# Hybrid attention and convolution transformer layers with a 32-expert MoE

A Trainium2 kernel in raw Bass, and a series of changes to it. Each change is traced through the code, then its result is given.

The program fills one `Queue` per engine with instructions, and each call such as `act(...)` or `pe.matmuls(...)` counts up its queue's `done` semaphore once, while loads and inserted splits count up signals of their own; a token is a pair of a signal and a count, and `after` lists the tokens to wait for. Weights are loaded by `sp` into a ring of `SLOT`-wide buffers, and `split_ahead` inserts into the `act` and `dve` queues the two-part split of each unit made with `split=True`, so that `pe` can multiply high and low parts. PSUM banks, ring slots and temporaries come from `Pool` objects that hand each buffer on together with the token of its last reader. Generators such as `diff`, `values_and_pool` and `attend` let independent chains be emitted in turns. The MoE tail routes 256 tokens to 32 experts, adds every expert's output into the four `y_acc` banks, and has a conditional section for experts with more than `CAP` tokens.

## The inputs

The reference program's inputs, by name, type and shape:

~~~text
x: float32 [1, 256, 1024]
ln1_g: float32 [1, 1024]
w_in: float32 [1, 1024, 8968]
b_gate: float32 [1, 4, 1024]
b_fgate: float32 [1, 8]
sinks: float32 [1, 8]
conv_w: float32 [1, 31, 512]
conv_b: float32 [1, 512]
conv_ln_g: float32 [1, 512]
conv_ln_b: float32 [1, 512]
w_br: float32 [1, 4, 512, 1024]
w_out: float32 [1, 1024, 1024]
ln2_g: float32 [1, 1024]
w_up: float32 [1, 1024, 5632]
ffn_conv_w: float32 [1, 3, 5632]
ffn_conv_b: float32 [1, 5632]
w_down: float32 [1, 2816, 1024]
rel_bias: float32 [32, 16]
final_g: float32 [1024]
positions_2: int32 [1, 256]
mem_2: float32 [1, 256, 1024]
attn_norm_g_2: float32 [1, 1024]
w_in_2: float32 [1, 1024, 2048]
w_pool_2: float32 [1, 4, 128, 128]
pool_scale_2: float32 [1, 512]
lambda_q1_2: float32 [1, 64]
lambda_k1_2: float32 [1, 64]
lambda_q2_2: float32 [1, 64]
lambda_k2_2: float32 [1, 64]
subln_g_2: float32 [1, 128]
w_out_2: float32 [1, 1024, 1024]
xattn_norm_g_2: float32 [1, 1024]
mem_norm_g_2: float32 [1, 1024]
w_cq_2: float32 [1, 1024, 1024]
w_ckv_2: float32 [1, 1024, 2048]
w_co_2: float32 [1, 1024, 1024]
ffn_norm_g_2: float32 [1, 1024]
w_router_2: float32 [1, 1024, 32]
b_router_2: float32 [1, 32]
w_gu_2: float32 [1, 32, 1024, 2048]
b_gu_2: float32 [1, 32, 2048]
w_down_2: float32 [1, 32, 1024, 1024]
b_down_2: float32 [1, 32, 1024]
final_norm_g_2: float32 [1024]
~~~

## The kernel

This version passes the check below. Parts that the changes do not touch are left out, as marked.

~~~python
import math
from contextlib import ExitStack
import concourse.bass as bass
import numpy as np
from concourse import mybir
F32 = mybir.dt.float32
F32R = mybir.dt.float32r
I32 = mybir.dt.int32
ALU = mybir.AluOpType
ACT = mybir.ActivationFunctionType
AX = mybir.AxisListType
P = 128
S = 256
TT = S // P
D = 1024
KT = D // P
BR = D // 2
BT = BR // P
HD = 64
SWA_H, KV_H = 8, 2
SWA_WINDOW = 128
FOX_H = MOBA_H = 8
CONV_W = 31
D_FF = 2816
FT = D_FF // P
BUCKETS, MAX_DIST = 32, 128
BIAS_H = SWA_H + MOBA_H
EPS1, EPS2 = 1e-6, 1e-5
NEG = -1e30
DIFF_H, DIFF_V = 4, 128
CHUNK = 64
ROT, THETA = 16, 500000.0
LAM_INIT = 0.8 - 0.6 * math.exp(-0.3 * 0)
X_H, X_HD = 4, 256
POOL_W = (2, 4, 8, 16)
NE, TOPK = 32, 4
ALPHA, LIMIT = 1.702, 7.0
CAP = 64
OVER = S * TOPK // (CAP + 1)
TOEP = 384
SIZES = dict(qa=512, ka=128, va=128, ub=1024, qc=512, kc=512, vc=512, fc=8, qd=512, kd=512, vd=512, gz=4 * D)
# ... lines 42 to 45 left out
SLOT = 2048
RING = 4
HIGHS = 2
AREAS = 29480
SMALL = 1848
def shape_constants():
# ... lines 52 to 70 left out
    parts["iota2"] = np.tile(np.arange(CAP), (P, 2))
# ... lines 72 to 98 left out
    def __init__(self, handle):
        self.handle, self.count = handle, 0
def tokens(after):
    if isinstance(after, tuple) and after and isinstance(after[0], Signal):
        return [after]
    return [t for a in after for t in tokens(a)]
class Queue:
    def __init__(self, done):
        self.done, self.items, self.seen = done, [], {}
# ... lines 108 to 114 left out
    def __call__(self, emit, after=()):
        self.done.count += 1
        self.items.append((self.waits(after), emit, self.done.handle, 1))
        return (self.done, self.done.count)
    def matmuls(self, products, after=()):
        for n, (out, lhs, rhs, start, stop, own) in enumerate(products):
            def emit(e, out=out, lhs=lhs, rhs=rhs, start=start, stop=stop):
                return e.matmul(out, lhs, rhs, start=start, stop=stop, skip_group_check=True)
            waits = self.waits([after if n == 0 else (), own])
            last = n == len(products) - 1
            self.items.append((waits, emit, self.done.handle if last else None, 1))
        self.done.count += 1
        return (self.done, self.done.count)
    def transposes(self, pairs, ident, after=()):
        for n, (out, src) in enumerate(pairs):
            def emit(e, out=out, src=src):
                return e.transpose(out, src, ident)
            last = n == len(pairs) - 1
            self.items.append((self.waits(after if n == 0 else ()), emit, self.done.handle if last else None, 1))
        self.done.count += 1
        return (self.done, self.done.count)
    def load(self, signal, transfers, after=()):
        for n, (dst, src) in enumerate(transfers):
            def emit(e, dst=dst, src=src):
                return e.dma_start(dst, src(e) if callable(src) else src)
            self.items.append((self.waits(after if n == 0 else ()), emit, signal.handle, 16))
            signal.count += 16
        return (signal, signal.count)
class Split:
    def __init__(self, hi, lo):
        self.hi, self.lo = hi, lo
    def __getitem__(self, where):
        return Split(self.hi[where], self.lo[where])
# ... lines 148 to 151 left out
    def __init__(self, ap, signal=None):
        self.ap, self.landed, self.free, self.held = ap, signal, [], False
class Pool:
    def __init__(self, buffers):
        self.idle = list(buffers)
    def take(self):
        b = self.idle.pop(0)
        assert not b.held
        b.held = True
        return b
    def release(self, b, readers):
        b.free, b.held = [readers], False
        self.idle.append(b)
# ... lines 165 to 172 left out
def hybrid_moe_program(nc, a, out, const_cols):
    ctx = ExitStack()
    with ctx:
        def sem(name):
            return Signal(ctx.enter_context(nc.semaphore(name)))
        byte_at, f32r_areas = {}, {}
        def sb(name, n, parts=P, dt=F32):
            at = -(-nc.sbuf_base // 32) * 32
            t = ctx.enter_context(nc.sbuf_tensor(name, [parts, n], dt))
            byte_at[t.name], f32r_areas[t.name] = at, []
            return t
        def rounded(ap):
            t, n = ap.tensor, ap.shape[1]
            at = ap.offset % t.shape[1]
            over = nc.alloc_sbuf_tensor_at(f"{t.name}_f32r_{len(f32r_areas[t.name])}", [P, n], F32R,
                                           offset=byte_at[t.name] + 4 * at)
            f32r_areas[t.name].insert(0, (at, n, over))
            return ap
# ... lines 191 to 203 left out
        flag_sb = ctx.enter_context(nc.sbuf_tensor("flag_sb", [P, 32], I32))
        pos_i = ctx.enter_context(nc.sbuf_tensor("pos_i", [P, S], I32))
        bank_t = [ctx.enter_context(nc.psum_tensor(f"bank{i}", [P, 512], F32)) for i in range(8)]
        banks = Pool([Buffer(t) for t in bank_t])
        diag_dram = nc.dram_tensor("diag_dram", (BIAS_H, TOEP), F32).ap()
        def C(name, p0=0, p1=P):
            at, w = const_cols[name]
            return const_sb[p0:p1, at:at + w]
# ... lines 212 to 214 left out
        def fence():
            return [(q.done, q.done.count) for q in (pe, act, dve, pool) if q.done.count]
        def tt(o, x, y, op, after=()):
            return dve(lambda e: e.tensor_tensor(o, x, y, op), after)
        def ts(o, x, s1, op1, s2=None, op2=None, after=()):
            if op2 is None:
                return dve(lambda e: e.tensor_scalar(o, x, s1, None, op1), after)
            return dve(lambda e: e.tensor_scalar(o, x, s1, s2, op1, op2), after)
        def stt(o, x, s, y, op1, op2, after=()):
            return dve(lambda e: e.scalar_tensor_tensor(out=o, in0=x, scalar=s, in1=y, op0=op1, op1=op2), after)
        def af(o, x, f, after=(), **k):
            return act(lambda e: e.activation(o, x, f, **k), after)
        def recip(o, x, after=()):
            return dve(lambda e: e.reciprocal(o, x), after)
        def neg_max(o, x, after=()):
            return dve(lambda e: e.tensor_reduce(o, x, AX.X, ALU.max, negate=True), after)
        def evac(o, x, after, on):
            if on is act:
                return af(o, x, ACT.Copy, after)
            return dve(lambda e: e.tensor_copy(o, x), after)
        free_at = [0]
        def area(n, *dims):
            at = free_at[0]
            free_at[0] += n
            assert free_at[0] <= AREAS, free_at[0]
            return arena[:, at:at + n]
        def tiles(ap, n):
            return ap.rearrange("p (n s) -> p n s", n=n)
        def slot(i):
            return arena[:, AREAS + i * SLOT:AREAS + (i + 1) * SLOT]
        slots = [0]
        def grow(ap, free):
            b = Buffer(rounded(ap), sem(f"slot{slots[0]}_loaded"))
            b.free = free
            slots[0] += 1
            return b
        ring = Pool([grow(slot(i), []) for i in range(RING)])
        highs = Pool([Buffer(rounded(slot(RING + i))) for i in range(HIGHS)])
        h_hi = tiles(rounded(slot(RING + HIGHS)), KT)
        hi_made, lo_made = sem("hi_made"), sem("lo_made")
        ahead, depth = {}, [1]
        def split_ahead(q, made, steps):
            place, got = ahead[q][-depth[0]], []
            for n, (emit, after) in enumerate(steps):
                made.count += 1
                q.items.insert(place + n, ([(s.handle, v) for s, v in tokens(after)], emit, made.handle, 1))
                got.append((made, made.count))
            ahead[q] = [ahead[q][1] + len(steps), len(q.items)]
            return got
        def unit(transfers, split=True):
            b = ring.take()
            b.token = sp.load(b.landed, [(v(b.ap), src) for v, src in transfers], after=b.free)
            if split:
                b.high = highs.take()
                parts = [(f32r(b.high.ap[:, c:c + SLOT // 2]), f32r(b.ap[:, c:c + SLOT // 2]), b.ap[:, c:c + SLOT // 2])
                         for c in (0, SLOT // 2)]
                r = split_ahead(act, hi_made, [(lambda e, hi=hi, full=full: e.activation(hi, full, ACT.Copy),
                                                [b.token, b.high.free]) for hi, _, full in parts])
                b.halves = split_ahead(dve, lo_made, [
                    (lambda e, hi=hi, lo=lo, full=full: e.tensor_tensor(lo, full, hi, ALU.subtract), [b.token, rh])
                    for rh, (hi, lo, full) in zip(r, parts)])
            return b
        def weights_of(u, view):
            return Split(view(f32r(u.high.ap)), view(f32r(u.ap)))
# ... lines 279 to 281 left out
        def split_tile(hi, x, after):
            hi, lo = f32r(hi), f32r(x)
            r = af(hi, x, ACT.Copy, after)
            return tt(lo, x, hi, ALU.subtract, [after, r])
        def both(hi, lo):
            return Split(f32r(hi), f32r(lo))
        def columns(w, c0, n=256):
            return unit([(lambda s: s[:, 0:KT * n].rearrange("p (k n) -> p k n", k=KT),
                          w[:, c0:c0 + n].rearrange("(k p) n -> p k n", p=P))])
        def small_load(name, dst, src, queue=act, after=()):
            return queue.load(sem(name), [(dst, src)], after)
        x = tiles(x_sb[:, :], KT)
        h = tiles(rounded(h_sb[:, :]), KT)
        xin = area(2 * D).rearrange("p (t d) -> p t d", t=TT)
        first_cols = 4 * P
        first_loaded = small_load("first_loaded", const_sb[:, 0:first_cols], a["consts"][:, 0:first_cols], queue=sp)
        x_loaded = small_load("x_loaded", xin, a["x"][0].rearrange("(t p) d -> p t d", p=P), queue=sp)
        rest_loaded = small_load("rest_loaded", const_sb[:, first_cols:], a["consts"][:, first_cols:], queue=sp)
        const_loaded = [first_loaded, rest_loaded]
        rows_in = [
# ... lines 302 to 309 left out
            [("conv_w", a["conv_w"][0], CONV_W * BT)],
        ]
        rows_sb = area(4 * P)
        col_at, rows_loaded = {}, []
        for t, group in enumerate(rows_in):
            r = 0
            s = sem(f"rows{t}_loaded")
            for name, src, n in group:
                flat = src if len(src.shape) == 1 else src.rearrange("a b -> (a b)")
                token = act.load(s, [(rows_sb[r:r + n, t * P:(t + 1) * P], flat.rearrange("(r p) -> r p", p=P))])
                col_at[name] = t * P + r
                r += n
            rows_loaded.append((token, r))
        def col(name, i=0):
            return cols_sb[:, col_at[name] + i:col_at[name] + i + 1]
        sm_at = [0]
        def small(n, p1=P):
            at = sm_at[0]
            sm_at[0] += -(-n // 8) * 8
            assert sm_at[0] <= SMALL
            return small_sb[0:p1, at:at + n]
        relb = small(BIAS_H, BUCKETS + 1)
        relb_ones = dve(lambda e: e.memset(relb, 1.0))
        relb_loaded = small_load("relb_loaded", relb[0:BUCKETS, :], a["rel_bias"], after=relb_ones)
        bfg = small(1, FOX_H)
        bfg_loaded = small_load("bfg_loaded", bfg, a["b_fgate"][0].rearrange("(h o) -> h o", o=1))
        sinks = small(SWA_H)
        sinks_loaded = small_load("sinks_loaded", sinks, a["sinks"][0:1, :].broadcast_to([P, SWA_H]))
        wfc = rounded(small(KT * FOX_H)).rearrange("p (k n) -> p k n", k=KT)
        w_in = a["w_in"][0]
        wfc_loaded = small_load("wfc_loaded", wfc,
                                w_in[:, OFF["fc"]:OFF["fc"] + FOX_H].rearrange("(k p) n -> p k n", p=P))
        lams = small(4 * HD)
        lam_sem = sem("lam_loaded")
        for i, n in enumerate(("lambda_q1_2", "lambda_k1_2", "lambda_q2_2", "lambda_k2_2")):
            lam_loaded = act.load(lam_sem, [(lams[:, i * HD:(i + 1) * HD], a[n][0:1, :].broadcast_to([P, HD]))])
        wrt = small(KT * NE).rearrange("p (k n) -> p k n", k=KT)
        wrt_loaded = small_load("wrt_loaded", wrt, a["w_router_2"][0].rearrange("(k p) n -> p k n", p=P))
        brt = small(NE)
        brt_loaded = small_load("brt_loaded", brt, a["b_router_2"][0:1, :].broadcast_to([P, NE]))
        pos_loaded = small_load("pos_loaded", pos_i[:, :], a["positions_2"][0:1, :].broadcast_to([P, S]))
        def turn(dst, src, ready):
            got = []
            for k in range(0, KT, 2):
                b = banks.take()
                done = pe.transposes([(b.ap[:, j * S + t * P:j * S + (t + 1) * P], src[:, t, (k + j) * P:(k + j + 1) * P])
                                      for j in range(2) for t in range(TT)], ident, after=[ready, first_loaded, b.free])
                got.append(evac(dst[:, k:k + 2, :], b.ap[:, :].rearrange("p (n s) -> p n s", n=2), done,
                                act if k % 4 else dve))
                banks.release(b, got[-1])
            return [got[k // 2] for k in range(KT)]
        eps_col = {}
        def inverse_root(mean, eps, done, dst):
            r = af(dst, mean, ACT.Sqrt, [done, eps_ready], bias=eps_col[eps])
            return recip(dst, dst, r)
        def sqrt_table():
            return af(spare[0:1, 0:1], ones[0:1, 0:1], ACT.Sqrt, first_loaded)
        rstd_free = [()]
        class Norm:
            def __init__(self, src, gain, eps, dst, dst_free=(), hi=None):
                self.src, self.gain, self.eps, self.dst, self.dst_free, self.hi = src, gain, eps, dst, dst_free, hi
                self.bank, self.squared, self.summed = banks.take(), [], 0
            def squares(self, k, n, ready, on=None):
                o, i = self.dst[:, k:k + n, :], self.src[:, k:k + n, :]
                if on is act or (on is None and (k // n) % 2):
# ... lines 375 to 383 left out
            def apply(self, out=None):
# ... lines 385 to 395 left out
                return got
        def rms(src, ready, gain, eps, dst, dst_free=(), hi=None):
            norm = Norm(src, gain, eps, dst, dst_free, hi)
            for k in range(0, KT, 2):
# ... lines 400 to 402 left out
            return norm.apply()
        def project(u, act_in, ready, take, n=2):
            w = weights_of(u, lambda s: s.rearrange("p (k n) -> p k n", k=KT))
            b = banks.take()
            prods = []
            for j in range(n):
                for k in range(KT):
                    prods += thrice(b.ap[:, j * S:(j + 1) * S], w[:, k, j * P:(j + 1) * P], act_in[:, k, :],
                                    k == 0, k == KT - 1, [ready[k], u.halves[2 * k // KT]])
            done = pe.matmuls(prods, after=b.free)
            release_unit(u, done)
            banks.release(b, take(b.ap[:, 0:n * S].rearrange("p (n s) -> p n s", n=n), done))
        def project_tokens(u, act_in, ready, take, n=256):
            w = weights_of(u, lambda s: s.rearrange("p (k n) -> p k n", k=KT))
            b = banks.take()
            done = pe.matmuls([m for t in range(TT) for k in range(KT)
                               for m in thrice(b.ap[:, t * n:(t + 1) * n], act_in[:, k, t * P:(t + 1) * P],
                                               w[:, k, :], k == 0, k == KT - 1, [ready[k], u.halves[2 * k // KT]])],
                              after=b.free)
            release_unit(u, done)
            banks.release(b, take(b.ap[:, 0:TT * n].rearrange("p (t n) -> p t n", t=TT), done))
# ... lines 424 to 460 left out
        fox_l, fox_rt = area(2 * S), area(2 * S)
        def fox_pair(rows, head):
            p0 = 32 * (head // 2)
            return rows[p0:p0 + 2, (head % 2) * S:(head % 2 + 1) * S]
# ... lines 465 to 477 left out
        toep_pool = Pool([Buffer(toep_a[:, i * S:(i + 1) * S], sem(f"toep{i}_loaded")) for i in range(8)])
        def toeplitz(head):
            t = toep_pool.take()
            src = bass.AP(diag_dram.tensor, head * TOEP, [[1, P], [1, S]])
            t.token = pool.load(t.landed, [(t.ap, src)], after=[stored, x_ready, t.free])
            return t
        def forget_gate():
# ... lines 485 to 505 left out
            return pool.load(s, [(fox_pair(fox_l, n)[0:1, :], zz[n:n + 1, :]) for n in range(FOX_H)] +
                             [(fox_pair(fox_rt, n)[1:2, :], ez[n:n + 1, :]) for n in range(FOX_H)],
                             after=[r, r2, one, one2])
        def keep(dst, on, scale=None, also=None):
            def take(src, done):
                if scale is not None:
                    r = af(dst, src, ACT.Copy, [done, cut_at], scale=scale) if on is act else \
                        ts(dst, src, scale, ALU.mult, after=[done, cut_at])
                else:
                    r = evac(dst, src, [done, cut_at], on)
                if also is not None:
                    also.append(r)
                return r
            return take
# ... lines 520 to 552 left out
        PARTS = (slice(0, 256), slice(256, 384))
# ... lines 554 to 572 left out
        neg_ready = ts(neg_sinks, sinks, -1.0, ALU.mult, after=sinks_loaded)
        def attend(e, ready, values, out_ap, out_free):
            b = banks.take()
            done = pe.transposes([(b.ap[:, 0:128], e.ap[:, 256:384]), (b.ap[:, 128:256], e.ap[:, 0:128]),
                                  (b.ap[:, 256:384], e.ap[:, 128:256])], ident, after=[ready, b.free])
            score_pool.release(e, done)
            p = prob_pool.take()
            got = evac(p.ap, b.ap[:, 0:384], [done, p.free, cut_at], act)
            banks.release(b, got)
            yield
            done = pe.matmuls([(out_ap, values(0), p.ap[:, 0:256], True, False, ()),
                               (out_ap[:, 128:256], values(1), p.ap[:, 256:384], False, True, ())],
                              after=[got, out_free])
            prob_pool.release(p, done)
            yield done
# ... lines 588 to 647 left out
        PAD = CONV_W - 1
# ... lines 649 to 657 left out
                def take(src, done):
                    t = tanh_pool.take()
                    r = af(t.ap, src[:, 1, :], ACT.Tanh, [done, t.free, cut_at], scale=0.5)
                    r = stt(glu[:, c, PAD:PAD + S], t.ap, 1.0, src[:, 0, :], ALU.add, ALU.mult, [r, zero])
                    tanh_pool.release(t, r)
                    made["pad"].append(r)
                    return r
# ... lines 665 to 707 left out
                def take(src, done):
                    for j in range(2):
                        r = af(gate[:, 2 * i + j, :], src[:, j, :], ACT.Tanh, [done, half_ready, cut_at],
                               bias=half_b[:, 2 * i + j:2 * i + j + 1], scale=0.5)
                        gate_ready[2 * i + j] = r
                    return r
# ... lines 714 to 766 left out
        for at_n, n in enumerate(order):
# ... lines 768 to 807 left out
            if n != order[-1]:
                next(memory)
        def add_residual(w, src, ready, norm, scale=None):
            got = []
            for i in range(4):
                def take(ps, done):
                    xs = x[:, 2 * i:2 * i + 2, :]
                    if scale is None:
                        r = tt(xs, ps, xs, ALU.add, done)
                    else:
                        r = stt(xs, ps, scale, xs, ALU.mult, ALU.add, done)
                    got.extend([r, r])
                    return r
# ... lines 821 to 865 left out
        convolved = []
        def ff_product(i, t, tv, ready):
            q = th_pool.take()
            r = af(q.ap, tv[:, 0, :], ACT.Tanh, [ready, q.free, ff_start], scale=0.5)
            r = stt(q.ap, q.ap, 1.0, tv[:, 0, :], ALU.add, ALU.mult, r)
            r = tt(ff[:, i, :], q.ap, tv[:, 1, :], ALU.mult, r)
            th_pool.release(q, r)
            uf_pool.release(t, r)
            full, hi, lo = ff[:, i, :], ffs.hi[:, i, :], ffs.lo[:, i, :]
            r = pool(lambda e: e.tensor_copy(hi, full), [r, ff_start])
            ff_ready[i] = pool(lambda e: e.tensor_tensor(lo, full, hi, ALU.subtract), r)
        w_up = a["w_up"][0]
        depth[0] = 2
        for i in range(FT):
            u = unit([(lambda s, j=j: s[:, :].rearrange("p (k n) -> p k n", k=KT)[:, :, j * P:(j + 1) * P],
                       w_up[:, j * D_FF + i * P:j * D_FF + (i + 1) * P].rearrange("(k p) n -> p k n", p=P))
                      for j in range(2)])
            def take(src, done):
                t = uf_pool.take()
                tv = t.ap.rearrange("p (n s) -> p n s", n=2)
                for j in range(2):
                    f = j * FT + i
                    r0 = af(tv[:, j, :], src[:, j, :], ACT.Identity, [done, t.free, ff_start, cols_ready],
                            bias=col("ffn_b", f), scale=col("tap2", f))
                r = r0
                for lag, tap in ((1, "tap1"), (2, "tap0")):
                    for j in range(2):
                        f = j * FT + i
                        r = stt(tv[:, j, lag:S], src[:, j, 0:S - lag], col(tap, f), tv[:, j, lag:S], ALU.mult, ALU.add, r)
                convolved.append((i, t, tv, r))
                return r
            project(u, hs, h_ready, take)
            if i:
                ff_product(*convolved[i - 1])
        ff_product(*convolved[-1])
        depth[0] = 1
        acc = [banks.take() for _ in range(4)]
        w_down = a["w_down"][0]
        for i in range(FT // 2):
            u = unit([(lambda s: s[:, :].rearrange("p (k n) -> p k n", k=2),
                       w_down[i * 256:(i + 1) * 256, :].rearrange("(k p) n -> p k n", p=P))])
            w = weights_of(u, lambda s: s.rearrange("p (k n) -> p k n", k=2))
            prods = []
            for kk in range(2):
                f = 2 * i + kk
# ... lines 911 to 944 left out
        w_in2 = a["w_in_2"][0]
        def rotate(dst, i, ready):
            b = banks.take()
            done = pe.matmuls([(b.ap[:, 0:S], C("rot"), dst[:, i, :], True, True, ready)], after=b.free)
            r1 = tt(dst[:, i, :], dst[:, i, :], cosine, ALU.mult, [done, rot_ready])
            t = rot_tmp.take()
            r2 = tt(t.ap, b.ap[:, 0:S], sine, ALU.mult, [done, rot_ready, t.free])
            banks.release(b, r2)
            r = tt(dst[:, i, :], dst[:, i, :], t.ap, ALU.add, [r1, r2])
            rot_tmp.release(t, r)
            return r
        rot_tmp = Pool([Buffer(arena[:, (4 + i) * S:(5 + i) * S]) for i in range(2)])
        rotated = {"uq": [()] * BT, "uk": [()] * BT}
        for i in range(2):
            project(columns(w_in2, BR + i * 256), hs, h_ready,
                    keep(uq[:, 2 * i:2 * i + 2, :], act, HD ** -0.5, made["uq"]))
            project(columns(w_in2, 2 * BR + i * 256), hs, h_ready,
                    keep(uk[:, 2 * i:2 * i + 2, :], dve, None, made["uk"]))
            if i:
                next(memory)
            for j in range(2 * i, 2 * i + 2):
                rotated["uq"][j] = rotate(uq, j, made["uq"][i])
                rotated["uk"][j] = rotate(uk, j, made["uk"][i])
        def values_and_pool():
            for i in range(2):
                project_tokens(columns(w_in2, 3 * BR + i * 256), h_in, in_ready,
                               keep(uv[:, :, i * 256:(i + 1) * 256], act, None, made["uv"]))
                yield
            for i in range(2):
                project(columns(w_in2, i * 256), h_in, in_ready, keep(up[:, 2 * i:2 * i + 2, :], act, None, made["up"]))
                yield
            yield from pooling()
        h_in, in_ready = hs, h_ready
        mix_ready = [()] * KT
        def pooling():
            M = 16
            two = [arena[:, 6 * S + i * (M + S):6 * S + (i + 1) * (M + S)] for i in range(2)]
            wp = unit([(lambda s: s[:, 0:BT * P].rearrange("p (g n) -> p g n", g=BT),
                        a["w_pool_2"][0].rearrange("g p n -> p g n"))], split=False)
            wpv = wp.ap[:, 0:BT * P].rearrange("p (g n) -> p g n", g=BT)
            zero = [dve(lambda e, t=t: e.memset(t[:, 0:M], 0.0), block2) for t in two]
            b = None
            r = ()
            for g, win in enumerate(POOL_W):
                u = up[:, g, :]
                r = dve(lambda e, u=u: e.tensor_copy(two[0][:, M:M + S], u), [made["up"], zero, r])
                cur = 0
                for i in range(g + 1):
                    s, d = two[cur], two[1 - cur]
                    r = tt(d[:, M:M + S], s[:, M:M + S], s[:, M - 2 ** i:M - 2 ** i + S], ALU.add, r)
                    cur = 1 - cur
                s, d = two[cur], two[1 - cur]
                r = stt(d[:, M:M + S], s[:, M:M + S], 1.0 / win, u, ALU.mult, ALU.subtract, r)
                r = tt(d[:, M:2 * M], s[:, M:2 * M], C("invc")[:, g * M:(g + 1) * M], ALU.mult, r)
                r = tt(d[:, M:2 * M], d[:, M:2 * M], u[:, 0:M], ALU.subtract, r)
                b = banks.take()
                done = pe.matmuls([(b.ap[:, 0:S], wpv[:, g, :], d[:, M:M + S], True, True, ())],
                                  after=[r, b.free, wp.token])
                r = ts(mix[:, g, :], b.ap[:, 0:S], col("pool_scale", g), ALU.mult, after=[done, block2])
                banks.release(b, r)
                mix_ready[g] = split_tile(mix_hi[:, g, :], mix[:, g, :], [r, block2])
                yield
            ring.release(wp, done)
        def diff(heads):
            for head in heads:
                maps = []
                for m in range(2):
# ... lines 1012 to 1017 left out
                    maps.append((e, r, sm, stat))
                (e0, r0, s0, st0), (e1, r1, s1, st1) = maps
                r = ts(s1, s1, lamv[:, 2:3], ALU.mult, after=[r1, lam_ready])
                for i, c in enumerate(PARTS):
                    r = ts(e1.ap[:, c], e1.ap[:, c], s1[:, i:i + 1], ALU.mult, after=r)
                    r = stt(e0.ap[:, c], e0.ap[:, c], s0[:, i:i + 1], e1.ap[:, c], ALU.mult, ALU.subtract, [r, r0])
                stats.release(st0, r)
                stats.release(st1, r)
                score_pool.release(e1, r)
                yield
                ob = banks.take()
                for step in attend(e0, [r, made["uv"]], lambda kb: uv[:, kb, head * P:(head + 1) * P],
                                   ob.ap[:, 0:S], ob.free):
                    if step is None:
                        yield
                    else:
                        done = step
                o = mix[:, BT + head, :]
                r = evac(o, ob.ap[:, 0:S], [done, block2], dve)
                banks.release(ob, r)
                t = rot_tmp.take()
                r2 = af(t.ap, o, ACT.Square, [r, t.free], scale=DIFF_V ** -0.5)
                b = banks.take()
                done = pe.matmuls([(b.ap[:, 0:S], ones, t.ap, True, True, ())], after=[r2, b.free])
# ... lines 1042 to 1116 left out
        x_tok = area(TT * D).rearrange("p (t d) -> p t d", t=TT)
        def turn_back(dst, src, ready):
            got = []
            for t in range(TT):
                for q in range(2):
                    b = banks.take()
                    done = pe.transposes([(b.ap[:, j * P:(j + 1) * P], src[:, 4 * q + j, t * P:(t + 1) * P])
                                          for j in range(4)], ident, after=[ready, b.free])
                    got.append(evac(dst[:, t, q * 512:(q + 1) * 512], b.ap[:, :], [done, moe0], act))
                    banks.release(b, got[-1])
            return got
        htok_ready = turn_back(h_tok, h, h_ready)
        xtok_ready = turn_back(x_tok, x, x_ready)
        def expert_table(n=NE):
            return area(TT * n).rearrange("p (t n) -> p t n", t=TT)
        logit, mask, tmp, tmp2, gates_x, pos_x, shift_x = (expert_table() for _ in range(7))
        top8 = area(TT * 8).rearrange("p (t n) -> p t n", t=TT)
        cnt = area(NE)
        scal = area(16)
        r = tt(logit, b.ap[:, 0:TT * NE].rearrange("p (t n) -> p t n", t=TT),
               brt.rearrange("p (o n) -> p o n", o=1).broadcast_to([P, TT, NE]), ALU.add, [done, brt_loaded, moe0])
        banks.release(b, r)
        for t in range(TT):
            r0 = dve(lambda e, t=t: e.max(top8[:, t, :], logit[:, t, :]), r)
        r = r0
        def spread(columns):
            return columns.broadcast_to([P, TT, NE])
        per_token = scal[:, 0:3 * TT].rearrange("p (n t o) -> p n t o", n=3, o=1)
        left, shift, total = (per_token[:, n, :, :] for n in range(3))
        least = spread(top8[:, :, TOPK - 1:TOPK])
        shifted = tt(shift_x, logit, spread(top8[:, :, 0:1]), ALU.subtract, r)
        ex = af(gates_x, shift_x, ACT.Exp, shifted)
        r = tt(mask, logit, least, ALU.is_gt, r)
        rt = tt(tmp, logit, least, ALU.is_equal, r)
        r = dve(lambda e: e.tensor_reduce(left, mask, AX.X, ALU.add), r)
        r = ts(left, left, -1.0, ALU.mult, float(TOPK), ALU.add, after=r)
        for t in range(TT):
            rt = dve(lambda e, t=t: e.tensor_tensor_scan(tmp2[:, t, :], ones[:, 0:NE], tmp[:, t, :], 0.0, ALU.mult,
                                                         ALU.add), rt)
        r = tt(tmp2, tmp2, spread(left), ALU.is_le, [r, rt])
        r = tt(tmp, tmp2, tmp, ALU.mult, r)
        r = mask_ready = tt(mask, mask, tmp, ALU.add, r)
        r = tt(gates_x, gates_x, mask, ALU.mult, [ex, r])
        r = dve(lambda e: e.tensor_reduce(total, gates_x, AX.X, ALU.add), r)
        r = recip(total, total, r)
        r = tt(gates_x, gates_x, spread(total), ALU.mult, r)
        gates_ready = r
        b = banks.take()
        done = pe.matmuls([(b.ap[:, 0:NE], C("tri"), mask[:, 0, :], True, True, ()),
                           (b.ap[:, NE:2 * NE], C("tri"), mask[:, 1, :], True, False, ()),
                           (b.ap[:, NE:2 * NE], ones, mask[:, 0, :], False, True, ()),
                           (b.ap[:, 2 * NE:3 * NE], ones, mask[:, 0, :], True, False, ()),
                           (b.ap[:, 2 * NE:3 * NE], ones, mask[:, 1, :], False, True, ())],
                          after=[mask_ready, b.free])
        r = stt(pos_x, b.ap[:, 0:TT * NE].rearrange("p (t n) -> p t n", t=TT), 1.0, mask, ALU.add, ALU.mult, done)
        pos_ready = ts(pos_x, pos_x, -1.0, ALU.add, after=r)
        r = evac(cnt, b.ap[:, 2 * NE:3 * NE], done, dve)
        banks.release(b, [r, pos_ready])
        cnt_ready = r
        r = dve(lambda e: e.tensor_reduce(scal[:, 6:7], cnt, AX.X, ALU.max), r)
        flag_ready = ts(flag_sb[:, 0:1], scal[:, 6:7], -float(CAP), ALU.add, 0.0, ALU.max, after=r)
        gates_e = area(S)[0:NE, :]
        b = banks.take()
        done = pe.transposes([(b.ap[0:NE, t * P:(t + 1) * P], gates_x[:, t, :]) for t in range(TT)], ident,
                             after=[gates_ready, b.free])
        ge_ready = evac(gates_e, b.ap[0:NE, 0:S], [done, moe0], dve)
        banks.release(b, ge_ready)
        bgu = area(2 * D)[0:NE, :]
        bdn = area(D)[0:NE, :]
        bgu_loaded = small_load("bgu_loaded", bgu, a["b_gu_2"][0], queue=pool, after=moe0)
        bdn_loaded = small_load("bdn_loaded", bdn, a["b_down_2"][0], queue=pool, after=moe0)
        fg_row = area(D)
        fg_loaded = small_load("fg_loaded", fg_row, a["final_norm_g_2"].rearrange("(o n) -> o n", o=1)
                               .broadcast_to([P, D]), queue=pool, after=moe0)
        y_acc = [banks.take() for _ in range(4)]
        bank_gate, bank_up, bank_down, bank_pick = (banks.take() for _ in range(4))
        w_gu, w_dn = a["w_gu_2"][0], a["w_down_2"][0]
        iota2 = C("iota2")
        xg_p = Pool([Buffer(area(512)) for _ in range(2)])
        sel_p = Pool([Buffer(area(512)) for _ in range(2)])
        seT_p = Pool([Buffer(area(256)) for _ in range(2)])
        glu_p = Pool([Buffer(area(3 * 512)) for _ in range(1)])
        hbT_p = Pool([Buffer(area(512)) for _ in range(1)])
        yb_p = Pool([Buffer(area(512)) for _ in range(2)])
        tbl = area(880)
# ... lines 1202 to 1207 left out
        def expert_weights(src_gu, src_dn):
            gu = [unit([(lambda s: s, src_gu(k))], split=False) for k in range(KT)]
            dn = [unit([(lambda s: s.rearrange("p (k n) -> p k n", k=2), src_dn(k))], split=False) for k in range(KT // 2)]
            return gu, dn
        def pick(pos, gate_of, ready):
            s = sel_p.take()
            sel, selg = s.ap[:, 0:256].rearrange("p (t n) -> p t n", t=TT), s.ap[:, 256:512].rearrange("p (t n) -> p t n", t=TT)
# ... lines 1215 to 1230 left out
            return xg, xg_ready, st, st_ready
        def expert_block(picked, weights, bias_row, bias_ready, between, last=False):
            xg, xg_ready, st, st_ready = picked
            gu, dn = weights
            sides = [(slice(0, CAP), 0), (slice(CAP, 2 * CAP), 512)]
            onehot = bias_row.broadcast_to([NE, CAP])
            prods = [(bk.ap[rows, :], onehot, bgu[:, c + base:c + base + 512], True, False, ())
                     for bk, base in ((bank_gate, 0), (bank_up, D)) for rows, c in sides]
            pe.matmuls(prods, after=[bank_gate.free, bank_up.free, bgu_loaded, bias_ready])
            for k in range(KT):
                lhs = xg.ap[:, k * CAP:(k + 1) * CAP]
                done = pe.matmuls([(bk.ap[rows, :], lhs, gu[k].ap[:, c + base:c + base + 512], False, k == KT - 1, ())
                                   for bk, base in ((bank_gate, 0), (bank_up, D)) for rows, c in sides],
                                  after=[gu[k].token, xg_ready])
                ring.release(gu[k], done)
            xg_p.release(xg, done)
            g = glu_p.take()
            ga, upv, th = (g.ap[:, i * 512:(i + 1) * 512] for i in range(3))
            r = ts(ga, bank_gate.ap[:, :], LIMIT, ALU.min, after=[done, g.free, moe0])
            bank_gate.free = [r]
            rt = af(th, ga, ACT.Tanh, [r, g.free], scale=ALPHA / 2)
            r = ts(upv, bank_up.ap[:, :], LIMIT, ALU.min, -LIMIT, ALU.max, after=[done, g.free])
            bank_up.free = [r]
            r = stt(upv, upv, 1.0, ga, ALU.add, ALU.mult, r)
            r = stt(upv, th, 1.0, upv, ALU.add, ALU.mult, [r, rt])
            result = between()
            done = pe.transposes([(bank_down.ap[:, j * P:(j + 1) * P], upv[:, j * P:(j + 1) * P]) for j in range(4)],
                                 ident, after=[r, bank_down.free])
            glu_p.release(g, done)
            hb = hbT_p.take()
            r = evac(hb.ap, bank_down.ap[:, :], [done, hb.free, moe0], act)
            bank_down.free = [r]
            for u in range(KT // 2):
                wv = dn[u].ap.rearrange("p (k n) -> p k n", k=2)
                prods = []
                for kk in range(2):
                    f = 2 * u + kk
                    lhs = hb.ap[:, (f % 4) * P + (f // 4) * CAP:(f % 4) * P + (f // 4 + 1) * CAP]
                    prods += [(bank_down.ap[rows, :], lhs, wv[:, kk, c:c + 512], f == 0, f == KT - 1, ())
                              for rows, c in sides]
                done = pe.matmuls(prods, after=[dn[u].token, r, bank_down.free])
                ring.release(dn[u], done)
            hbT_p.release(hb, done)
            y = yb_p.take()
            r = evac(y.ap, bank_down.ap[:, :], [done, y.free, moe0], act)
            bank_down.free = [r]
            def scatter():
                fin = pe.matmuls([(y_acc[2 * t + c].ap[:, :], st.ap[c * CAP:(c + 1) * CAP, t * P:(t + 1) * P],
                                   y.ap[c * CAP:(c + 1) * CAP, :], False, last, ()) for t in range(TT) for c in range(2)],
                                 after=[r, st_ready])
                yb_p.release(y, fin)
                seT_p.release(st, fin)
                return fin
            return result, scatter
        def pick_expert(e):
            return pick(lambda t: pos_x[:, t, e:e + 1], lambda t: gates_x[:, t, e:e + 1], [pos_ready, gates_ready])
        picked = pick_expert(0)
        scatter = None
        for e in range(NE):
            weights = expert_weights(lambda k: w_gu[e, k * P:(k + 1) * P, :],
                                     lambda k: w_dn[e, k * 256:(k + 1) * 256, :].rearrange("(k p) n -> p k n", p=P))
            def between(e=e):
                if scatter is not None:
                    scatter()
                else:
                    pe.matmuls([(y_acc[2 * t + c].ap[:, :], gates_e[:, t * P:(t + 1) * P],
                                 bdn[:, c * 512:(c + 1) * 512], True, False, ()) for t in range(TT) for c in range(2)],
                               after=[ge_ready, bdn_loaded, [y.free for y in y_acc]])
                return pick_expert(e + 1) if e + 1 < NE else None
            picked, scatter = expert_block(picked, weights, ident[0:NE, e:e + 1], const_loaded, between)
        y_done = scatter()
        outside = [(q, q.done, q.seen, q.items) for q in (pe, act, dve, sp)]
        for q, name in ((pe, "over_pe"), (act, "over_act"), (dve, "over_dve"), (sp, "over_sp")):
            q.items.append((q.waits(flag_ready), None, None, 0))
            inside = []
            q.items.append(("section", inside, flag_sb[0:1, 0:1]))
            q.items, q.done, q.seen = inside, sem(name), dict(q.seen)
        T = tbl[:, 0:64].rearrange("p (t n) -> p t n", t=TT)
        big = tbl[:, 64:128].rearrange("p (t n) -> p t n", t=TT)
# ... lines 1310 to 1339 left out
        bk.free = [table_ready, owners_ready]
        sp.items.append((sp.waits(owners_ready), None, None, 0))
        owner_of = {}
        for n in range(OVER):
# ... lines 1344 to 1354 left out
            over_done = scatter()
        dve.items.append((dve.waits(over_done), None, None, 0))
        for q, done_signal, seen, items in outside:
            q.done, q.seen, q.items = done_signal, seen, items
# ... lines 1359 to 1362 left out
        for t in range(TT):
# ... lines 1364 to 1371 left out
            stores.append(sp.load(out_sem, [(outv[:, t, :], y_sb[:, t, :])], after=r))
        sp.items.append((sp.waits(stores), None, None, 0))
        block = ctx.enter_context(nc.Block())
        def run(e, items):
            for item in items:
                if item[0] == "section":
# ... lines 1378 to 1402 left out
INPUTS = ["x", "ln1_g", "w_in", "b_gate", "b_fgate", "sinks", "conv_w", "conv_b", "conv_ln_g", "conv_ln_b", "w_br",
# ... lines 1404 to 1408 left out
def kernel(**inputs):
# ... lines 1410 to 1416 left out
    a = {name[3:]: nc.dram_tensor(name, v.shape, mybir.dt.from_np(v.dtype), kind="ExternalInput").ap()
         for name, v in arrays.items()}
    out = nc.dram_tensor("out", (1, S, D), F32, kind="ExternalOutput").ap()
# ... lines 1420 to 1423 left out
~~~

## The check

Each version is built for the chip and then run in the instruction-level simulator with its race detector on. The run must end, and the outputs must be finite and agree with the reference within bounds. A version can fail by a data race (a PSUM bank conflict among them), a semaphore race, a deadlock, NaN or inf, wrong values, a read of memory that it has not written, or a refusal by the build. The simulator fills memory that was never written with NaN and refuses most reads of bytes that still belong to an earlier tile.

## Change 1, to the kernel above

~~~diff
--- before.py
+++ after.py
@@ -252,14 +252,14 @@
         highs = Pool([Buffer(rounded(slot(RING + i))) for i in range(HIGHS)])
         h_hi = tiles(rounded(slot(RING + HIGHS)), KT)
         hi_made, lo_made = sem("hi_made"), sem("lo_made")
-        ahead, depth = {}, [1]
+        ahead = {}
         def split_ahead(q, made, steps):
-            place, got = ahead[q][-depth[0]], []
+            place, got = ahead[q].pop(0), []
             for n, (emit, after) in enumerate(steps):
                 made.count += 1
                 q.items.insert(place + n, ([(s.handle, v) for s, v in tokens(after)], emit, made.handle, 1))
                 got.append((made, made.count))
-            ahead[q] = [ahead[q][1] + len(steps), len(q.items)]
+            ahead[q] = [p + len(steps) for p in ahead[q]] + [len(q.items)]
             return got
         def unit(transfers, split=True):
             b = ring.take()
@@ -875,7 +875,6 @@
             r = pool(lambda e: e.tensor_copy(hi, full), [r, ff_start])
             ff_ready[i] = pool(lambda e: e.tensor_tensor(lo, full, hi, ALU.subtract), r)
         w_up = a["w_up"][0]
-        depth[0] = 2
         for i in range(FT):
             u = unit([(lambda s, j=j: s[:, :].rearrange("p (k n) -> p k n", k=KT)[:, :, j * P:(j + 1) * P],
                        w_up[:, j * D_FF + i * P:j * D_FF + (i + 1) * P].rearrange("(k p) n -> p k n", p=P))
@@ -898,7 +897,6 @@
             if i:
                 ff_product(*convolved[i - 1])
         ff_product(*convolved[-1])
-        depth[0] = 1
         acc = [banks.take() for _ in range(4)]
         w_down = a["w_down"][0]
         for i in range(FT // 2):
@@ -1137,29 +1135,23 @@
                brt.rearrange("p (o n) -> p o n", o=1).broadcast_to([P, TT, NE]), ALU.add, [done, brt_loaded, moe0])
         banks.release(b, r)
         for t in range(TT):
-            r0 = dve(lambda e, t=t: e.max(top8[:, t, :], logit[:, t, :]), r)
-        r = r0
-        def spread(columns):
-            return columns.broadcast_to([P, TT, NE])
-        per_token = scal[:, 0:3 * TT].rearrange("p (n t o) -> p n t o", n=3, o=1)
-        left, shift, total = (per_token[:, n, :, :] for n in range(3))
-        least = spread(top8[:, :, TOPK - 1:TOPK])
-        shifted = tt(shift_x, logit, spread(top8[:, :, 0:1]), ALU.subtract, r)
-        ex = af(gates_x, shift_x, ACT.Exp, shifted)
-        r = tt(mask, logit, least, ALU.is_gt, r)
-        rt = tt(tmp, logit, least, ALU.is_equal, r)
-        r = dve(lambda e: e.tensor_reduce(left, mask, AX.X, ALU.add), r)
-        r = ts(left, left, -1.0, ALU.mult, float(TOPK), ALU.add, after=r)
-        for t in range(TT):
-            rt = dve(lambda e, t=t: e.tensor_tensor_scan(tmp2[:, t, :], ones[:, 0:NE], tmp[:, t, :], 0.0, ALU.mult,
-                                                         ALU.add), rt)
-        r = tt(tmp2, tmp2, spread(left), ALU.is_le, [r, rt])
-        r = tt(tmp, tmp2, tmp, ALU.mult, r)
-        r = mask_ready = tt(mask, mask, tmp, ALU.add, r)
-        r = tt(gates_x, gates_x, mask, ALU.mult, [ex, r])
-        r = dve(lambda e: e.tensor_reduce(total, gates_x, AX.X, ALU.add), r)
-        r = recip(total, total, r)
-        r = tt(gates_x, gates_x, spread(total), ALU.mult, r)
+            r = dve(lambda e, t=t: e.max(top8[:, t, :], logit[:, t, :]), r)
+            least = top8[:, t, TOPK - 1:TOPK]
+            r = dve(lambda e, t=t, least=least: e.tensor_scalar(mask[:, t, :], logit[:, t, :], least, 0.0, ALU.is_gt,
+                                                                ALU.add, accum_out=scal[:, t:t + 1]), r)
+            r = ts(scal[:, t:t + 1], scal[:, t:t + 1], -1.0, ALU.mult, float(TOPK), ALU.add, after=r)
+            r = ts(tmp[:, t, :], logit[:, t, :], least, ALU.is_equal, after=r)
+            r = dve(lambda e, t=t: e.tensor_tensor_scan(tmp2[:, t, :], ones[:, 0:NE], tmp[:, t, :], 0.0, ALU.mult,
+                                                        ALU.add), r)
+            r = stt(tmp[:, t, :], tmp2[:, t, :], scal[:, t:t + 1], tmp[:, t, :], ALU.is_le, ALU.mult, r)
+            r = tt(mask[:, t, :], mask[:, t, :], tmp[:, t, :], ALU.add, r)
+            mask_ready = r
+            r = ts(scal[:, 2 + t:3 + t], top8[:, t, 0:1], -1.0, ALU.mult, after=r)
+            ex = af(gates_x[:, t, :], logit[:, t, :], ACT.Exp, r, bias=scal[:, 2 + t:3 + t])
+            r = tt(gates_x[:, t, :], gates_x[:, t, :], mask[:, t, :], ALU.mult, ex)
+            r = dve(lambda e, t=t: e.tensor_reduce(scal[:, 4 + t:5 + t], gates_x[:, t, :], AX.X, ALU.add), r)
+            r = recip(scal[:, 4 + t:5 + t], scal[:, 4 + t:5 + t], r)
+            r = ts(gates_x[:, t, :], gates_x[:, t, :], scal[:, 4 + t:5 + t], ALU.mult, after=r)
         gates_ready = r
         b = banks.take()
         done = pe.matmuls([(b.ap[:, 0:NE], C("tri"), mask[:, 0, :], True, True, ()),
@@ -1175,6 +1167,20 @@
         cnt_ready = r
         r = dve(lambda e: e.tensor_reduce(scal[:, 6:7], cnt, AX.X, ALU.max), r)
         flag_ready = ts(flag_sb[:, 0:1], scal[:, 6:7], -float(CAP), ALU.add, 0.0, ALU.max, after=r)
+        h_tok = area(TT * D).rearrange("p (t d) -> p t d", t=TT)
+        x_tok = area(TT * D).rearrange("p (t d) -> p t d", t=TT)
+        def turn_back(dst, src, ready):
+            got = []
+            for t in range(TT):
+                for q in range(2):
+                    b = banks.take()
+                    done = pe.transposes([(b.ap[:, j * P:(j + 1) * P], src[:, 4 * q + j, t * P:(t + 1) * P])
+                                          for j in range(4)], ident, after=[ready, b.free])
+                    got.append(evac(dst[:, t, q * 512:(q + 1) * 512], b.ap[:, :], [done, moe0], act if q else dve))
+                    banks.release(b, got[-1])
+            return got
+        htok_ready = turn_back(h_tok, h, h_ready)
+        xtok_ready = turn_back(x_tok, x, x_ready)
         gates_e = area(S)[0:NE, :]
         b = banks.take()
         done = pe.transposes([(b.ap[0:NE, t * P:(t + 1) * P], gates_x[:, t, :]) for t in range(TT)], ident,
@@ -1292,10 +1298,6 @@
             def between(e=e):
                 if scatter is not None:
                     scatter()
-                else:
-                    pe.matmuls([(y_acc[2 * t + c].ap[:, :], gates_e[:, t * P:(t + 1) * P],
-                                 bdn[:, c * 512:(c + 1) * 512], True, False, ()) for t in range(TT) for c in range(2)],
-                               after=[ge_ready, bdn_loaded, [y.free for y in y_acc]])
                 return pick_expert(e + 1) if e + 1 < NE else None
             picked, scatter = expert_block(picked, weights, ident[0:NE, e:e + 1], const_loaded, between)
         y_done = scatter()
~~~

This change makes `split_ahead` always insert at the oldest position in `ahead`, works out the router's gates token tile by token tile, repeats `turn_back` after the flag, and drops the matmuls of `gates_e` with `bdn`. Two things are to be checked: whether `y_acc` is opened by a `start=True` product and receives the `bdn` term, and whether each early split waits only on work that can finish before it.

`y_acc` takes four banks, and the products left that write them stand in `scatter`, with `False, last` as start and stop. The removed `else` branch of `between` held the `True` products of `gates_e` with `bdn`; they opened each bank and put in the gated `b_down` rows. Eight idle banks are taken in rotation. Just before, `turn_back` fills four with `h` and four with `x`, and `gates_x` takes one more, so `y_acc` gets three banks of `h` and one of `x`.

The Trainium skill's PSUM page says that an fp32 transpose sets has_written bits, and that a matmul without the start flag adds where a bit is set. Block `j` = 3 is the last write in each of these banks, so in columns 384 to 511 expert 0's products add to old activations.

`ahead[q].pop(0)` with one append keeps the list's length, and a split two units back waits on a load and on matmuls whose own waits name items in front of its place. The splits hold. The sums keep stale data and lack the down bias, so the output is wrong.

Verdict: it gives wrong values.

Result: the version gave wrong values.

~~~text
output 0 (1, 256, 1024): relative error 2.138e-01 (under 2e-2 is asked for); farthest at (0, 207, 476): 26.835941314697266 for 10.27625846862793
~~~

## Change 2, to the kernel above

~~~diff
--- before.py
+++ after.py
@@ -898,7 +898,6 @@
             if i:
                 ff_product(*convolved[i - 1])
         ff_product(*convolved[-1])
-        depth[0] = 1
         acc = [banks.take() for _ in range(4)]
         w_down = a["w_down"][0]
         for i in range(FT // 2):
~~~

This change leaves `depth[0]` at 2 after the `w_up` loop, so all later splits are inserted two units back. Two things are to be checked: whether the matmuls that free `b.high` wait on nothing that `act` or `dve` issues after the inserted split, and whether the `hi_made` and `lo_made` counts still rise in queue order.

`HIGHS = 2`, and `highs` is first in, first out, so unit n takes the `b.high` that unit n-2 gave back. At depth 2 its splits go to the end that the queue had when unit n-2 was split, raised by the 2 steps of unit n-1. The matmuls of unit n-2 in `project` and `project_tokens` wait on `b.free`, `ready[k]` and `u.halves`. `columns(...)` is evaluated as an argument, and these functions append nothing to `act` or `dve` before `pe.matmuls`, so those tokens belong to items in front of the place. For `w_down`, every `ff` tile is emitted by `ff_product` and `acc` is taken before the loop begins. The wait on `b.high.free` looks only backwards.

Write L for the recorded queue end. Unit n-1 fills places L(n-3)+2 and L(n-3)+3, and unit n starts at L(n-2)+2. Since L(n-2) is at least L(n-3)+2, unit n comes behind unit n-1. `act` raises `hi_made`, `dve` raises `lo_made`, each by 2 per unit, in count order. The inserted items leave the `done` counts alone.

Verdict: it passes the check.

Result: the version passed the check.

## Change 3, to the kernel above

~~~diff
--- before.py
+++ after.py
@@ -875,7 +875,6 @@
             r = pool(lambda e: e.tensor_copy(hi, full), [r, ff_start])
             ff_ready[i] = pool(lambda e: e.tensor_tensor(lo, full, hi, ALU.subtract), r)
         w_up = a["w_up"][0]
-        depth[0] = 2
         for i in range(FT):
             u = unit([(lambda s, j=j: s[:, :].rearrange("p (k n) -> p k n", k=KT)[:, :, j * P:(j + 1) * P],
                        w_up[:, j * D_FF + i * P:j * D_FF + (i + 1) * P].rearrange("(k p) n -> p k n", p=P))
~~~

This change leaves `depth[0]` at 1 through the `w_up` loop, so its splits are inserted one unit back instead of two. Two things are to be checked: whether each split's waits on `b.token` and `b.high.free` can be met at its new place in `act` and `dve`, and whether `u.halves` still names the counts that the `project` matmuls need.

At depth 1 the place is `ahead[q][-1]`, the queue's end when the previous unit was split. For unit i of `w_up` that is behind everything emitted by unit i-2's `project`, including its `Identity` activations on `act` and its `stt` taps on `dve`. `b.high` was last used by unit i-2, as `HIGHS = 2`, and the matmuls that free it wait on a bank, on `h_ready` and on unit i-2's halves, all in front of the place. `b.token` is an `sp` load that waits for the ring slot's earlier reader, and `RING = 4`. The `Identity` activations and `stt` taps of unit i-1 stand behind the place, and no wait of unit i's splits names them.

`split_ahead` returns the counts it has just raised, two per unit, so `u.halves` holds two `lo_made` tokens. `project` picks `u.halves[2 * k // KT]`: k from 0 to 3 takes the first 1024 columns, k from 4 to 7 the second. Each low step waits on its `hi_made` token, so one token covers both parts. The place is behind unit i-1's splits, which keeps the counts in queue order.

Verdict: it passes the check.

Result: the version passed the check.

## Change 4, to the kernel above

This one passes the check and is taken as given; later changes start from it.

~~~diff
--- before.py
+++ after.py
@@ -288,7 +288,7 @@
         def columns(w, c0, n=256):
             return unit([(lambda s: s[:, 0:KT * n].rearrange("p (k n) -> p k n", k=KT),
                           w[:, c0:c0 + n].rearrange("(k p) n -> p k n", p=P))])
-        def small_load(name, dst, src, queue=act, after=()):
+        def small_load(name, dst, src, queue=pool, after=()):
             return queue.load(sem(name), [(dst, src)], after)
         x = tiles(x_sb[:, :], KT)
         h = tiles(rounded(h_sb[:, :]), KT)
@@ -316,7 +316,7 @@
             s = sem(f"rows{t}_loaded")
             for name, src, n in group:
                 flat = src if len(src.shape) == 1 else src.rearrange("a b -> (a b)")
-                token = act.load(s, [(rows_sb[r:r + n, t * P:(t + 1) * P], flat.rearrange("(r p) -> r p", p=P))])
+                token = pool.load(s, [(rows_sb[r:r + n, t * P:(t + 1) * P], flat.rearrange("(r p) -> r p", p=P))])
                 col_at[name] = t * P + r
                 r += n
             rows_loaded.append((token, r))
@@ -342,7 +342,7 @@
         lams = small(4 * HD)
         lam_sem = sem("lam_loaded")
         for i, n in enumerate(("lambda_q1_2", "lambda_k1_2", "lambda_q2_2", "lambda_k2_2")):
-            lam_loaded = act.load(lam_sem, [(lams[:, i * HD:(i + 1) * HD], a[n][0:1, :].broadcast_to([P, HD]))])
+            lam_loaded = pool.load(lam_sem, [(lams[:, i * HD:(i + 1) * HD], a[n][0:1, :].broadcast_to([P, HD]))])
         wrt = small(KT * NE).rearrange("p (k n) -> p k n", k=KT)
         wrt_loaded = small_load("wrt_loaded", wrt, a["w_router_2"][0].rearrange("(k p) n -> p k n", p=P))
         brt = small(NE)
@@ -966,14 +966,20 @@
                 rotated["uq"][j] = rotate(uq, j, made["uq"][i])
                 rotated["uk"][j] = rotate(uk, j, made["uk"][i])
         def values_and_pool():
-            for i in range(2):
+            def values(i):
                 project_tokens(columns(w_in2, 3 * BR + i * 256), h_in, in_ready,
                                keep(uv[:, :, i * 256:(i + 1) * 256], act, None, made["uv"]))
-                yield
+            values(0)
+            yield
             for i in range(2):
                 project(columns(w_in2, i * 256), h_in, in_ready, keep(up[:, 2 * i:2 * i + 2, :], act, None, made["up"]))
-                yield
-            yield from pooling()
+            pools = pooling()
+            next(pools)
+            yield
+            values(1)
+            next(pools)
+            yield
+            yield from pools
         h_in, in_ready = hs, h_ready
         mix_ready = [()] * KT
         def pooling():
@@ -983,15 +989,16 @@
                         a["w_pool_2"][0].rearrange("g p n -> p g n"))], split=False)
             wpv = wp.ap[:, 0:BT * P].rearrange("p (g n) -> p g n", g=BT)
             zero = [dve(lambda e, t=t: e.memset(t[:, 0:M], 0.0), block2) for t in two]
-            b = None
+            def gp(o, x, y, op, after):
+                return pool(lambda e: e.tensor_tensor(o, x, y, op), after)
             r = ()
             for g, win in enumerate(POOL_W):
                 u = up[:, g, :]
-                r = dve(lambda e, u=u: e.tensor_copy(two[0][:, M:M + S], u), [made["up"], zero, r])
+                r = pool(lambda e, u=u: e.tensor_copy(two[0][:, M:M + S], u), [made["up"], zero, r])
                 cur = 0
                 for i in range(g + 1):
                     s, d = two[cur], two[1 - cur]
-                    r = tt(d[:, M:M + S], s[:, M:M + S], s[:, M - 2 ** i:M - 2 ** i + S], ALU.add, r)
+                    r = gp(d[:, M:M + S], s[:, M:M + S], s[:, M - 2 ** i:M - 2 ** i + S], ALU.add, r)
                     cur = 1 - cur
                 s, d = two[cur], two[1 - cur]
                 r = stt(d[:, M:M + S], s[:, M:M + S], 1.0 / win, u, ALU.mult, ALU.subtract, r)
@@ -1026,7 +1033,7 @@
                 score_pool.release(e1, r)
                 yield
                 ob = banks.take()
-                for step in attend(e0, [r, made["uv"]], lambda kb: uv[:, kb, head * P:(head + 1) * P],
+                for step in attend(e0, [r, made["uv"][head // 2]], lambda kb: uv[:, kb, head * P:(head + 1) * P],
                                    ob.ap[:, 0:S], ob.free):
                     if step is None:
                         yield
~~~

## Change 5, on top of change 4

~~~diff
--- before.py
+++ after.py
@@ -994,11 +994,11 @@
             r = ()
             for g, win in enumerate(POOL_W):
                 u = up[:, g, :]
-                r = pool(lambda e, u=u: e.tensor_copy(two[0][:, M:M + S], u), [made["up"], zero, r])
+                r = dve(lambda e, u=u: e.tensor_copy(two[0][:, M:M + S], u), [made["up"], zero, r])
                 cur = 0
                 for i in range(g + 1):
                     s, d = two[cur], two[1 - cur]
-                    r = gp(d[:, M:M + S], s[:, M:M + S], s[:, M - 2 ** i:M - 2 ** i + S], ALU.add, r)
+                    r = tt(d[:, M:M + S], s[:, M:M + S], s[:, M - 2 ** i:M - 2 ** i + S], ALU.add, r)
                     cur = 1 - cur
                 s, d = two[cur], two[1 - cur]
                 r = stt(d[:, M:M + S], s[:, M:M + S], 1.0 / win, u, ALU.mult, ALU.subtract, r)
~~~

This change moves the pooling copy into `two[0]` and the window sums from `pool` back to `dve`, leaving the new step order as it is. Two things are to be checked: whether each window's copy into `two[0]` comes after the previous window's last reads of `two`, and whether the `dve` copy and sums wait on `made["up"]`, `zero` and the preceding write.

Window g runs g + 1 sums between `two[0]` and `two[1]`, after which `stt` writes the other buffer as `d`. For g = 0 and g = 2 that `d` is `two[0]`, the buffer which the next copy overwrites. The last reader of `d` is the matmul `done`. `ts(mix[:, g, :], ...)` waits on `done`, and its token becomes `r`. The next copy waits on `[made["up"], zero, r]`, so it follows the matmul's read, and the earlier `dve` reads lie in the chain that led to `r`.

The `dve` copy names `made["up"]`, and both `project` calls on `up` are emitted before the first `next(pools)`, so both tokens are in the list. `zero` holds both memsets of columns 0 to 15. The largest shift is 8, so a sum starts reading at column 8 or later, and every later write starts at column 16. Each `tt` takes the preceding `r`, the first of them the copy's token, so every sum waits for the write it reads even on the same engine. `stt` then takes the last sum's token.

Verdict: it passes the check.

Result: the version passed the check.

## Change 6, on top of change 4

~~~diff
--- before.py
+++ after.py
@@ -288,7 +288,7 @@
         def columns(w, c0, n=256):
             return unit([(lambda s: s[:, 0:KT * n].rearrange("p (k n) -> p k n", k=KT),
                           w[:, c0:c0 + n].rearrange("(k p) n -> p k n", p=P))])
-        def small_load(name, dst, src, queue=pool, after=()):
+        def small_load(name, dst, src, queue=act, after=()):
             return queue.load(sem(name), [(dst, src)], after)
         x = tiles(x_sb[:, :], KT)
         h = tiles(rounded(h_sb[:, :]), KT)
~~~

This change sets the default queue of `small_load` back to `act`, while the `rows_sb` and `lams` loads stay on `pool`. Two things are to be checked: whether every reader of a small buffer waits on its load's own token and not on the issuing queue's order, and whether the load into `relb` still follows the `relb_ones` memset.

`small_load` makes a fresh `sem(name)` and one transfer per call, so each token is its own signal with a count of 16. The printed readers name that token: `neg_ready` is made `after=sinks_loaded`, and the `logit` addition waits on `brt_loaded`. A token holds no engine, so a reader waits for the landed data whether `act` or `pool` issued the transfer. Calls that give a queue, such as `bgu_loaded` with `queue=pool` and `x_loaded` with `queue=sp`, keep it. `rows_sb` and `lams` have signals of their own, so no signal is shared by two queues.

`relb_ones` is a `dve` memset without `after`, and `relb_loaded` passes it as `after`. `Queue.load` puts that wait on its first transfer. The Trainium skill's DMA page says that such a wait happens on the issuing sequencer before dispatch, so `act` issues the load only once the memset is done. The load then writes rows `0:BUCKETS` and leaves the last row at 1.0. The memset waits on nothing, so `act` is not held in a circle.

Verdict: it passes the check.

Result: the version passed the check.
